# A change to a kernel

A Trainium2 kernel in raw Bass. Each change is traced through the code before it is run; then its result is given, and at the end why.

## The inputs

From the reference program:

~~~python
D_MODEL = 1024
BATCH = 1
SEQ = 1024
DEPTH = 1
PLE_DIM = 256
EPS = 1e-6
GLA_HEADS = 4
GLA_DK = 64
GLA_DV = 128
GLA_RANK = 16
GLA_TAU = 16.0
GLA_CHUNK = 64
GLA_WIDTH = GLA_HEADS * GLA_DV
NSA_HEADS = 8
NSA_KV_HEADS = 2
NSA_GROUP = NSA_HEADS // NSA_KV_HEADS
NSA_DH = 64
NSA_WIDTH = NSA_HEADS * NSA_DH
NSA_KVW = NSA_KV_HEADS * NSA_DH
CMP_LEN = 32
CMP_STRIDE = 16
CMP_HIDDEN = 2 * NSA_DH
SLC_BLOCK = 64
SLC_TOPN = 16
WINDOW = 512
Q_BLOCK = 128
N_BRANCH = 3
ROPE_THETA = 500000.0
ROPE_DIM = NSA_DH // 4
MIX_WIDTH = GLA_WIDTH + NSA_WIDTH
SPLIT_SIZES = [
    GLA_HEADS * GLA_DK,
    GLA_HEADS * GLA_DK,
    GLA_WIDTH,
    GLA_RANK,
    GLA_WIDTH,
    NSA_WIDTH,
    NSA_KVW, NSA_KVW,
    NSA_KVW, NSA_KVW,
    NSA_KVW, NSA_KVW,
    NSA_HEADS * N_BRANCH,
    NSA_WIDTH,
]
IN_WIDTH = int(sum(SPLIT_SIZES))
SPLIT_POINTS = [int(v) for v in np.cumsum(SPLIT_SIZES)[:-1]]
kernel_name = "hymba_gla_nsa_sandwich_ple"
_drawn_inputs = setup_inputs
def setup_inputs(seed: int = 0) -> dict:
    key = jax.random.key(seed)
    ks = jax.random.split(key, 24)
    f32 = jnp.float32
    def nrm(k, shape, scale):
        return jax.random.normal(k, shape, f32) * scale
    def gain(k, shape):
        return 1.0 + 0.01 * jax.random.normal(k, shape, f32)
    L = DEPTH
    return {
        "x": nrm(ks[0], (BATCH, SEQ, D_MODEL), 1.0),
        "p": nrm(ks[1], (DEPTH, BATCH, SEQ, PLE_DIM), 1.0),
        "pre_norm": gain(ks[2], (L, D_MODEL)),
        "w_in": nrm(ks[3], (L, D_MODEL, IN_WIDTH), D_MODEL ** -0.5),
        "gla_a_up": nrm(ks[4], (L, GLA_RANK, GLA_HEADS * GLA_DK), GLA_RANK ** -0.5),
        "gla_a_bias": nrm(ks[5], (L, GLA_HEADS * GLA_DK), 0.1),
        "gla_out_norm": gain(ks[6], (L, GLA_DV)),
        "cmp_pos_k": nrm(ks[7], (L, CMP_LEN, NSA_DH), 0.02),
        "cmp_w1_k": nrm(ks[8], (L, CMP_LEN * NSA_DH, CMP_HIDDEN), (CMP_LEN * NSA_DH) ** -0.5),
        "cmp_w2_k": nrm(ks[9], (L, CMP_HIDDEN, NSA_DH), CMP_HIDDEN ** -0.5),
        "cmp_pos_v": nrm(ks[10], (L, CMP_LEN, NSA_DH), 0.02),
        "cmp_w1_v": nrm(ks[11], (L, CMP_LEN * NSA_DH, CMP_HIDDEN), (CMP_LEN * NSA_DH) ** -0.5),
        "cmp_w2_v": nrm(ks[12], (L, CMP_HIDDEN, NSA_DH), CMP_HIDDEN ** -0.5),
        "w_out": nrm(ks[13], (L, MIX_WIDTH, D_MODEL), MIX_WIDTH ** -0.5),
        "post_norm": gain(ks[14], (L, D_MODEL)),
        "ple_proj": nrm(ks[15], (L, PLE_DIM, D_MODEL), PLE_DIM ** -0.5),
        "ple_gate": nrm(ks[16], (L, D_MODEL, D_MODEL), D_MODEL ** -0.5),
        "ple_norm": gain(ks[17], (L, D_MODEL)),
    }
def setup_inputs(seed=0):
    import zlib
    import numpy as np
    out = dict(_drawn_inputs(seed))
    spreads = {}
    factors = {'pre_norm': 4.432,
     'gla_out_norm': 46.924,
     'cmp_pos_k': 90.107,
     'cmp_pos_v': 157.159,
     'post_norm': 124.55,
     'ple_norm': 200.0,
     'gla_a_bias': 2.776}
    for name, (base, spread) in spreads.items():
        noise = np.random.default_rng([zlib.crc32(name.encode()), seed]).standard_normal(out[name].shape)
        drawn = base * np.exp(spread * noise) if base else spread * noise
        out[name] = __import__('jax').numpy.asarray(drawn.astype(out[name].dtype))
    for name, factor in factors.items():
        out[name] = (out[name] * factor).astype(out[name].dtype)
    return out
~~~

## The kernel

This version passes the check below. Parts that the changes do not touch are left out, as marked.

~~~python
from contextlib import ExitStack
import numpy as np
import concourse.bass as bass
from concourse import mybir
F32 = mybir.dt.float32
F32R = mybir.dt.float32r
BF16 = mybir.dt.bfloat16
U16 = mybir.dt.uint16
U32 = mybir.dt.uint32
ALU = mybir.AluOpType
ACT = mybir.ActivationFunctionType
FREE = mybir.AxisListType.X
P = 128
SEQ, DM = 1024, 1024
NT = SEQ // P
KD = DM // P
EPS = 1e-6
GH, GDK, GDV, RANK = 4, 64, 128, 16
# ... lines 19 to 32 left out
RROWS = 112
# ... lines 34 to 41 left out
def shape_constants():
# ... lines 43 to 69 left out
    for n, z in enumerate(LEVELS):
        g[:, n] = (j // z == t // z) & (j % z < z // 2) & (t % z >= z // 2)
    return c, m, g.reshape(P, -1)
def chunk_plan():
    return [("ag", True, KD, 6, 304), ("gqk", True, KD, 8, 512), ("gv", False, KD, 8, 512),
            ("kv3", False, KD, 8, 512), ("nq", False, KD, 8, 512), ("gz", False, KD, 8, 512),
            ("nzA", True, KD, 4, 512), ("nzB", True, KD, 4, 512),
            ("woA", False, 2 * KD, 8, 512), ("woB", False, 2 * KD, 8, 512),
            ("pgA", False, 2 * KD, 8, 512), ("ppA", False, 2 * (PLE // P), 8, 512),
            ("pgB", False, 2 * KD, 8, 512), ("ppB", False, 2 * (PLE // P), 8, 512)]
def build_program(nc, a):
    chunks = chunk_plan()
    cidx = {c[0]: i for i, c in enumerate(chunks)}
    piece0 = [sum(c[2] for c in chunks[:i]) for i in range(len(chunks) + 1)]
    bank0 = [sum(c[3] for c in chunks[:i]) for i in range(len(chunks) + 1)]
    RAW, SPLIT = 3, 3
# ... lines 86 to 88 left out
    def region(kb):
        at = used[0]
        used[0] += int(kb * 1024)
        return at
    def sb(name, shape, dt, at):
        return nc.alloc_sbuf_tensor_at(name, shape, dt, offset=at)
# ... lines 95 to 97 left out
    R4 = region(22)
# ... lines 99 to 105 left out
    Wh = sb("w_hi", [P, SPLIT, 512], F32R, R2 + 6144)
    Wl = sb("w_lo", [P, SPLIT, 512], F32R, R2 + 12288)
    GQK = sb("gla_qkT", [P, 4, SEQ], F32, R3)
    GV = sb("gla_v", [P, NT, 512], F32, R3 + 16384)
    KSW = sb("rot_keys", [P, NT, 4, DH], F32, R4)
    AG = sb("gate_rank_T", [P, SEQ], F32, R4 + 8192)
    RT = sb("inv_rms_rows", [P, SEQ], F32, R4 + 4096)
    RTZ = sb("inv_rms_rows_again", [P, SEQ], F32, R4 + 16384)
# ... lines 114 to 116 left out
    AGW = sb("rank_w_lo48_hi", [P, KD, RROWS + 256], F32R, R3)
    AGL = sb("rank_w_lo256", [P, KD, 256], F32R, R3 + 11776)
    PW = sb("pos_products", [P, 16, P], F32, R3 + 20480)
    PS_ = sb("pos_sums", [P, 2, P], F32, R3 + 28672)
    SG = sb("sigmoid_tmp", [P, 4, 512], F32, R4 + 8192)
# ... lines 122 to 132 left out
    def sm(name, shape, dt=F32, size=4):
# ... lines 134 to 136 left out
        at = small[0]
        small[0] += (n + 31) // 32 * 32
        assert small[0] <= R8 + int(7.9 * 1024)
        return sb(name, shape, dt, at)
# ... lines 141 to 143 left out
    st2 = sm("stats_gated", [P, 3, 8])
# ... lines 145 to 152 left out
    SU = sm("exp_sum", [P, 4 * 48])
# ... lines 154 to 160 left out
    HCT = sb("cmp_hT", [P, 2, 128], F32, R4)
    SC = sb("cmp_sig", [P, 2, P], F32, R4 + 1024)
    rrow = nc.dram_tensor("inv_rms_row", [1, SEQ], F32, kind="Internal").ap()
    GAU = sb("gla_a_up", [P, 256], F32, R4 + 20480)
    GGN = sb("gla_gain", [P, GDV], F32, R4 + 21504)
    GBI = sb("gla_bias", [P, 2], F32, R4 + 22016)
# ... lines 167 to 169 left out
    GB = sb("gla_b", [P, 2, SEQ], F32, R4 + 12288)
    XB = [sb(f"gla_x{i}", [P, 2, SEQ], F32, at) for i, at in enumerate((R7, R7 + 8192, R6))]
    ATT = sb("gla_att", [P, NT, GH, P], F32, R6 + 16384)
    GM = sb("gla_masks", [P, len(LEVELS), P], F32, R4 + 8192)
    DG = sb("gla_diag", [P, NT, GH], F32, R4 + 20480)
    GBL = sb("gla_decay_last", [P, 2, NT], F32, R4 + 22432)
    KTN = sb("gla_k_dec_tok", [P, NT, 256], F32, R7 + 8192)
    GS = sb("gla_state", [P, NT - 1, 2, P], F32, R4 + 12288)
# ... lines 178 to 183 left out
    PWN = sb("p_win", [P, 2, GRP, WT * P], F32, R4)
    PCM = sb("p_cmp", [P, 2, GRP, 64], F32, R4 + 20480)
# ... lines 186 to 200 left out
    MIX = sb("mixed", [P, NT, DM], F32, R3)
    GPO = sb("post_gain", [P, DM], F32, R4)
    GPL = sb("ple_gain", [P, DM], F32, R4 + 4096)
    TMP = sb("out_tmp", [P, 3, DM], F32, R4 + 8192)
    HTh = sb("hT_hi", [P, KD, SEQ], F32R, R1)
    HTl = sb("hT_lo", [P, KD, SEQ], F32R, R6)
    GATE = sb("ple_gate_e", [P, NT, DM], F32, R3)
# ... lines 208 to 213 stand in the diff
    PSUM = ctx.enter_context(nc.psum_tensor("psum", [P, 8, 512], F32))
    def bank(i):
        return PSUM[:, i, :]
    def sem(name):
        return ctx.enter_context(nc.semaphore(name))
    s_const = sem("const_in")
    s_small = sem("small_in")
# ... lines 221 to 239 left out
    s_xhi = sem("xT_hi_made")
    s_xlo = sem("xT_lo_made")
    s_raw = [sem(f"w_raw_in{i}") for i in range(RAW)]
    s_whi = sem("w_hi_made")
    s_wlo = sem("w_lo_made")
# ... lines 245 to 324 left out
    s_nlo = sem("nsaT_lo")
    s_hss = sem("mix_sumsq")
    s_hr = sem("mix_rms")
    s_hh = sem("h_made")
    s_htr = sem("h_turned")
    s_hhi = sem("hT_hi_made")
    s_hlo = sem("hT_lo_made")
    s_ptr = sem("p_turned")
# ... lines 333 to 338 stand in the diff
    s_tss = sem("last_sumsq")
    s_tr = sem("last_rms")
    s_to = sem("last_normed")
    s_ty = sem("last_gained")
    s_tf = sem("last_tile_made")
    s_oh = sem("h_stored")
    s_acc = sem("out_added")
    s_out = sem("out_stored")
    plain = {"gv", "nq", "woA", "woB"}
    wide = {"woA", "woB", "pgA", "pgB", "ppA", "ppB"}
    def reader(c, b):
        name = chunks[c][0]
        if name in plain:
            return "A" if b % 2 == 0 else "D"
        return "A" if name in ("pgA", "pgB") else "D"
    order = [(c, b) for c in range(len(chunks)) for b in range(chunks[c][3])]
# ... lines 355 to 362 left out
    def wait_chunk_read(eng, c):
        last = {reader(c, b): b for b in range(chunks[c][3])}
        for b in last.values():
            wait_read(eng, c, b)
    piece = [(c, k) for c in range(len(chunks)) for k in range(chunks[c][2])]
    def final_piece(c):
        return chunks[c][2] - (2 if chunks[c][0] in wide else 1)
    def place(c, b):
        col, t = divmod(b, 4)
        return t + 4 * (chunks[c][0][2] == "B"), slice(512 * col, 512 * col + 512)
    used_count = []
    for c, k in piece:
        used_count.append((used_count[-1] if used_count else 0) + (c > 0 and k < final_piece(c)))
    def wait_used(eng, i):
        c, k = piece[i]
        if k < final_piece(c):
            eng.wait_ge(s_wused, used_count[i])
        elif k == chunks[c][2] - 1:
            eng.wait_ge(s_bank, bank0[c + 1])
        else:
            eng.wait_ge(s_bank, bank0[c] + 4)
    def normed(t):
        return TMP[:, t]
    def w_hi(i):
        if i < KD:
# ... lines 388 to 400 stand in the diff
        return AGR[:, i] if i < KD else raw[:, i % RAW]
    def wait_loaded(eng, i):
        if i < KD:
            eng.wait_ge(s_ag[[lo <= i < hi for lo, hi in LOADS].index(True)], 48)
        else:
            eng.wait_ge(s_raw[i % RAW], 16 * ((i - KD) // RAW + 1))
    def turned_parts(u):
        lo, hi = GROUPS[min(u // 4, 2)]
        ks = [2 * (u % 4), 2 * (u % 4) + 1] if u < KD else [u - KD]
        return [(k, lo, hi, bank(3 + u % 5)[:, n * 256:n * 256 + (hi - lo) * P]) for n, k in enumerate(ks)]
# ... lines 411 to 413 left out
    def gla_out(t, h):
        at = t % 2 * 256 + h // 2 * P
        return bank(t // 2 * 2 + h % 2)[:, at:at + P]
# ... lines 417 to 426 left out
    EARLY = 4
# ... lines 428 to 438 left out
    for s, (kv, qt, br) in enumerate(steps):
# ... lines 440 to 443 left out
    for s_, (kv_, qt_, br_) in enumerate(steps):
# ... lines 445 to 473 left out
    def buffer_free(s):
        if s < 6:
            return 0
        late = EARLY <= s // 3 < EARLY + 2 and s % 3 == 1
        return first_unit[s - 5 + late]
# ... lines 479 to 487 left out
    def attention_timeline():
        ops, after = {}, {}
# ... lines 490 to 518 left out
        for u, (kind, _, half) in enumerate(stacks):
            before = [v for v in range(u) if stack_bank[v] == stack_bank[u]]
            late = 16 if u >= soon else 0
            ops["stack_turn", u] = "P", {"q": 600, "k": 600, "c": 450}[kind], late
# ... lines 523 to 527 left out
            ops["stack_hi", u] = "A", {"q": 1200, "k": 600, "c": 280}[kind], late
            after["stack_hi", u] = [("stack_turn", u)]
            ops["stack_lo", u] = "V", {"q": 1390, "k": 690, "c": 290}[kind], late
            after["stack_lo", u] = [("stack_hi", u)]
            if kind == "k":
                pair = stacks[u][1]
                n = 2 * half + pair
                ops["even_keys", n] = "S", 1350, late
                after["even_keys", n] = [("stack_lo", u)]
                ops["even_in", n] = f"even keys {n}", 2700, late
                after["even_in", n] = [("even_keys", n)]
                ops["odd_keys", n] = "S", 650, late
                after["odd_keys", n] = [("even_in", n)]
                ops["odd_in", n] = f"odd keys {n}", 2200, late
                after["odd_in", n] = [("odd_keys", n)]
        for s, step in enumerate(steps):
# ... lines 544 to 570 left out
        for u, (s, i) in enumerate(units):
            j = s // 3
            few = steps[s][2] == 0
            if not few:
                ops["scale", u] = "G", 1038, s
                after["scale", u] = [("gates", s)]
            ops["turn", u] = "P", 380 if few else 600, s
            after["turn", u] = [("cscale", s) if few else ("scale", u), ("low", u - TRING), ("stack_lo", soon - 1)]
# ... lines 579 to 607 left out
        for n in range(2):
            ops["wo_load", n] = "S", 380, 60
            after["wo_load", n] = [("stack_turn", len(stacks) - 1)]
            ops["wo_in", n] = f"first output piece {n}", 2600, 60
# ... lines 612 to 618 left out
        kinds = ["z_turn", "z_hi", "z_lo", "wo_load", "wo_hi", "wo_lo", "wo_mm", "gla_rms", "gla_gate", "values", "half", "output", "gated", "low", "high", "turn", "gate", "gates", "cmax", "cexp", "csub", "cmask", "clow", "cscale", "scale",
# ... lines 620 to 624 left out
        after = {op: [d for d in after[op] if d in ops] for op in ops}
# ... lines 626 to 637 left out
        def lay(backwards, rank, weight):
# ... lines 639 to 644 left out
            while heads:
                best = None
                for kind, op in heads.items():
# ... lines 648 to 650 left out
                    at = max(free.get(eng, 0) - overlap.get(eng, 0), ready[op])
                    key = at + weight * rank[op], at
                    if best is None or key < best[0]:
                        best = key, kind
                (_, at), kind = best
                op = heads.pop(kind)
                eng = ops[op][0]
                free[eng] = end[op] = at + ops[op][1]
# ... lines 659 to 687 left out
    def _(sp):
# ... lines 689 to 693 left out
        def load_rank_pieces(n):
            lo, hi = LOADS[n]
            rows, w = slice(lo * P, hi * P), a["w_in"][0]
            for at, col, size in ((0, NG_, 32), (32, GA, RANK), (48, NKC, 256)):
                sp.dma_start(AGR[:, lo:hi, at:at + size],
                             w[rows, col:col + size].rearrange("(k p) c -> p k c", p=P)).then_inc(s_ag[n], 16)
        def load_piece(i):
            c, k = piece[i]
            name = chunks[c][0]
            if i >= KD + RAW:
                sp.wait_ge(s_wlo, i - RAW + 1)
# ... lines 705 to 709 left out
            if name[:2] in ("wo", "pg", "pp"):
                w = {"wo": a["w_out"], "pg": a["ple_gate"], "pp": a["ple_proj"]}[name[:2]][0]
# ... lines 712 to 739 left out
        sp.wait_ge(s_wlo, KD)
        for n, (w1, w2, pe) in enumerate((("cmp_w1_k", "cmp_w2_k", "cmp_pos_k"),
# ... lines 742 to 748 left out
        for i in range(KD + RAW, piece0[cidx["nzB"]] + RAW):
            load_piece(i)
            if i == piece0[cidx["gqk"]] + 6:
                sp.wait_ge(s_rt, 2)
                sp.dma_start(rrow, RT[0:1, :]).then_inc(s_rst, 16)
            if i == piece0[cidx["nzA"]] + 5:
# ... lines 755 to 757 left out
            if i == piece0[cidx["gv"]] + 4:
# ... lines 759 to 761 left out
        for kind, n in timeline:
            if kind == "load":
                load_piece(piece0[cidx["nzB"]] + n)
            elif kind == "wo_load":
                sp.wait_ge(s_qtr, len(stacks))
                load_piece(piece0[cidx["woA"]] + n)
            elif kind == "masks":
                sp.wait_ge(s_qtr, stacks.index(("q", 3, 0)) + 1)
                sp.dma_start(MK[:], a["masks"]).then_inc(s_mk, 16)
            elif kind == "even_keys":
                even_keys(n % 2, n // 2)
# ... lines 773 to 780 stand in the diff
            elif 0 < n <= NT:
                sp.dma_start(H[:, n - 1], a["x"][0, (n - 1) * P:n * P, :]).then_inc(s_h, 16)
            elif n == NT + 1:
                sp.dma_start(GPO[:], a["post_norm"][0].partition_broadcast(P)).then_inc(s_gn, 16)
                sp.dma_start(GPL[:], a["ple_norm"][0].partition_broadcast(P)).then_inc(s_gn, 16)
        for t in (4, 5):
            sp.wait_ge(s_hh, t + 1)
            sp.dma_start(a["out"][0, t * P:(t + 1) * P, :], H[:, t]).then_inc(s_oh, 16)
# ... lines 789 to 799 left out
    def _(pe):
        pe.wait_ge(s_const, 32)
        def turn_x(u):
            if u >= 5:
                pe.wait_ge(s_xlo, u - 4)
# ... lines 805 to 809 left out
        def project_rank(group, k):
            lo, hi = GROUPS[group]
            pe.wait_ge(s_wlo, k + 1)
            pe.wait_ge(s_xlo, 4 * group + k // 2 + 1 if group < 2 else 2 * KD)
# ... lines 814 to 822 left out
            for m in (1, 2):
                wh = AGW[:, k, RROWS + P * (m - 1):RROWS + P * m]
                wl = AGL[:, k, P * (m - 1):P * m]
                pe.matmul(out(m, P), wh, xh, start=first, stop=False)
                pe.matmul(out(m, P), wh, xl, start=False, stop=False)
                mm = pe.matmul(out(m, P), wl, xh, start=False, stop=last)
# ... lines 829 to 868 left out
        def project(name, tokens, ready=None, begin=0, first_order=None, between={}):
            c = cidx[name]
            _, moving, kt, banks, _ = chunks[c]
            cuts = [(m * P, (m + 1) * P) for m in range(4)]
            for k in range(kt):
                i = piece0[c] + k
                pe.wait_ge(s_wlo, i + 1)
                wh, wl = w_hi(i), w_lo(i)
                kk, col = divmod(k, 2) if name in wide else (k, 0)
                first, final = kk == 0, k >= final_piece(c)
                xh, xl = tokens(kk)
                for b in range(4 * col, 4 * col + 4) if name in wide else range(banks):
# ... lines 881 to 884 left out
                    elif first and c > 0 and b < chunks[c - 1][3]:
                        wait_read(pe, c - 1, b)
                    if moving:
                        lo, hi = cuts[b if name in gate_bank else b // 2]
                        ts = slice(0, 512) if name in gate_bank else slice(b % 2 * 512, b % 2 * 512 + 512)
                        ops = ((wh[:, lo:hi], xh[:, ts]), (wh[:, lo:hi], xl[:, ts]), (wl[:, lo:hi], xh[:, ts]))
                        out = bank(gate_bank[name][b] if name in gate_bank else b)[0:hi - lo, :]
                    else:
                        t = place(c, b)[0] if name in wide else b
                        ts = slice(t * P, t * P + P)
                        ops = ((xh[:, ts], wh), (xh[:, ts], wl), (xl[:, ts], wh))
                        out = bank(b)
                    for n, (lhs, rhs) in enumerate(ops):
# ... lines 898 to 918 left out
        def diagonal(t):
# ... lines 920 to 922 left out
            for ct in range(2):
                at = t * GH + 2 * ct
                mm = pe.matmul(bank(7)[:, at:at + 64], QKP[:, ct, t * P:(t + 1) * P],
# ... lines 926 to 977 left out
        def decay_level(lev, chunk):
# ... lines 979 to 981 left out
            for half in range(2):
# ... lines 983 to 987 left out
                for i in range(4):
                    t = 4 * half + i
                    for ct in range(2):
                        for par in range(2):
                            r, at = slice(64 * par, 64 * par + 64), (2 * i + ct) * 64
# ... lines 993 to 995 left out
                            mm = pe.matmul(bank(level_bank(lev, half, par))[0:m, at:at + 64], own[:, 0:m], later,
# ... lines 997 to 1051 left out
        def gate_piece(k):
            c = cidx["nzB"]
            i = piece0[c] + k
            pe.wait_ge(s_wlo, i + 1)
            wh, wl = Wh[:, i % SPLIT], Wl[:, i % SPLIT]
            for b in range(4):
                at = gate_bank["nzB"][b]
                if k == 0 and at in gate_bank["nzA"]:
                    wait_read(pe, cidx["nzA"], gate_bank["nzA"].index(at))
                elif k == 0:
                    pe.wait_ge(s_oge, gla_out_read(at))
                out, cols = bank(at), slice(b * P, (b + 1) * P)
                pe.matmul(out, wh[:, cols], XTh[:, k, 512:1024], start=(k == 0), stop=False)
                pe.matmul(out, wh[:, cols], XTl[:, k, 512:1024], start=False, stop=False)
                mm = pe.matmul(out, wl[:, cols], XTh[:, k, 512:1024], start=False, stop=False)
            mm.then_inc(s_wused, 1)
        def gate_end(b):
            c = cidx["nzB"]
            out, cols = bank(gate_bank["nzB"][b]), slice(b * P, (b + 1) * P)
            for k in range(WHOLE, KD):
                i = piece0[c] + k
                if b == 0:
                    pe.wait_ge(s_wlo, i + 1)
                wh, wl = Wh[:, i % SPLIT], Wl[:, i % SPLIT]
                pe.matmul(out, wh[:, cols], XTh[:, k, 512:1024], start=False, stop=False)
                pe.matmul(out, wh[:, cols], XTl[:, k, 512:1024], start=False, stop=False)
                mm = pe.matmul(out, wl[:, cols], XTh[:, k, 512:1024], start=False, stop=(k == KD - 1))
# ... lines 1079 to 1142 left out
        def turn(u):
# ... lines 1144 to 1155 left out
            else:
                for g in range(GRP):
                    at = head_column(g)
                    mm = pe.transpose(out[:, at:at + P], probs(s)[:, g, i * P:i * P + P], ident)
# ... lines 1160 to 1222 left out
        project("woA", mixed(0), output_bank)
        pe.wait_ge(s_pin, 16)
        for u in range(4):
            wait_read(pe, cidx["woA"], 4 + u)
# ... lines 1227 to 1230 left out
        project("woB", mixed(1), lambda b: pe.wait_ge(s_pplo, b - 3) if b >= 4 else wait_read(pe, cidx["woA"], b))
        def turn_h(group):
            pe.wait_ge(s_hh, 4 * group + 4)
# ... lines 1234 to 1244 left out
        def turned_p(k):
            return pTh[:, k], pTl[:, k]
        turn_h(0)
        project("pgA", turned_h(0), lambda b: pe.wait_ge(s_hlo, b + 1))
        turn_h(1)
        project("ppA", turned_p, lambda b: pe.wait_ge(s_hlo, KD + b + 1))
        project("pgB", turned_h(1))
        c = cidx["ppB"]
        for t in range(4):
            for half, kk in ((0, 0), (0, 1), (1, 0), (1, 1)):
# ... lines 1255 to 1265 stand in the diff
    def _(act):
        chain = [0]
        def link(ins):
            chain[0] += 1
            ins.then_inc(s_a, 1)
            act.wait_ge(s_a, chain[0])
        act.wait_ge(s_const, 32)
        act.activation(first_table[:], CT[:, C_ONE:C_ONE + 2], ACT.Copy)
        def split_hi(i):
# ... lines 1275 to 1281 stand in the diff
        def take_hi(u):
            act.wait_ge(s_xtr, u + 1)
            for k, lo, hi, ps in turned_parts(u):
                ins = act.activation(XTh[:, k, lo * P:hi * P], ps, ACT.Copy, scale=gpre[:, k:k + 1])
            ins.then_inc(s_xhi, 1)
        def sum_squares(t):
            act.wait_ge(s_x[t], 16)
            link(act.activation(DUMP[:, 0], XN[:, t], ACT.Square, accum_out=st[:, 0, t:t + 1]))
# ... lines 1290 to 1302 left out
        for k in range(SPLIT):
            split_hi(KD + k)
        for half in range(2):
            act.wait_ge(s_rrow, half + 1)
            act.activation(RT[:, half * 512:half * 512 + 512], bank(6 + half), ACT.Copy).then_inc(s_rt, 1)
        def read_out(c, banks=None):
            name = chunks[c][0]
            for b in banks or range(chunks[c][3]):
                ps, done = bank(b), bank0[c] + b + 1
                mine = reader(c, b) == "A"
                out = None
                if name in plain and mine:
                    act.wait_ge(s_bank, done)
                    scale = st[:, 2, b:b + 1] if name in ("gv", "nq") else 1.0
                    if name == "gv":
                        out = GV[:, b]
                    elif name == "nq":
                        act.wait_ge(s_kdec, 1)
                        out = NQ[:, b].rearrange("p h d -> p (h d)")
                    else:
                        t, cols = place(c, b)
                        out = MIX[:, t, cols]
                    act.activation(out, ps, ACT.Copy, scale=scale).then_inc(s_eva, 1)
                elif name == "kv3":
                    act.wait_ge(s_bank, done)
                    v = ps.rearrange("p (r w c) -> p r w c", r=2, w=2)
                    act.activation(KSW[:, b].rearrange("p (r c) d -> p r (c d)", r=2), v[:, :, 0], ACT.Copy,
                                   scale=st[:, 2, b:b + 1])
                    act.activation(VS[:, b, :, :, 0:DH], v[:, :, 1].rearrange("p r (c d) -> p r c d", c=2),
                                   ACT.Copy, scale=st[:, 2, b:b + 1]).then_inc(s_vhi, 1)
                elif name == "gz":
                    act.wait_ge(s_bank, done)
                    if b >= 2:
                        wait_read(act, c, b - 2)
                    else:
                        act.wait_ge(s_cp, 2 * len(LEVELS))
                    act.activation(SG[:, b % 2], ps, ACT.Sigmoid, scale=st[:, 2, b:b + 1]).then_inc(s_sig, 1)
                elif name == "nzA":
                    gate_sigmoid(0, b)
                elif name in ("pgA", "pgB"):
                    act.wait_ge(s_bank, done)
                    t, cols = place(c, b)
                    act.activation(GATE[:, t, cols], ps, ACT.Sigmoid).then_inc(s_eva, 1)
# ... lines 1346 to 1353 left out
        def softplus(n):
# ... lines 1355 to 1359 left out
            if n == 1:
                act.activation(GLS[:], GLS[:], ACT.Exp, scale=-1.0).then_inc(s_soft, 1)
            else:
                act.activation(GLS[:], GLS[:], ACT.Ln, bias=1.0).then_inc(s_sp, 1)
        def decay_exponents(lev):
            z, x = LEVELS[lev], XB[lev % 3]
            act.wait_ge(s_dec_d, lev + 1)
            act.activation(halves(x, z, True), halves(x, z, True), ACT.Exp, scale=-1.0 / 16)
            act.activation(halves(x, z, False), halves(x, z, False), ACT.Exp, scale=1.0 / 16).then_inc(s_dec_e, 1)
        def decays_from_start():
            act.wait_ge(s_lv, 10)
            act.activation(XB[1][:], GB[:], ACT.Exp, scale=1.0 / 16).then_inc(s_dec_t, 1)
            act.activation(GBL[:], GB[:].rearrange("p c (t j) -> p c t j", j=P)[:, :, :, P - 1], ACT.Exp,
                           scale=1.0 / 16)
        def decays_to_end():
            act.wait_ge(s_ddk, 1)
            act.activation(XB[2][:], XB[2][:], ACT.Exp, scale=1.0 / 16).then_inc(s_dec_t, 1)
        def keys_to_tokens():
            act.wait_ge(s_qdec, 1)
            for w in range(4):
                act.wait_ge(s_kt, w + 1)
                act.activation(KTN[:, 2 * w:2 * w + 2].rearrange("p t c -> p (t c)"), bank(w),
                               ACT.Copy).then_inc(s_ktn, 1)
        def gla_outputs():
            for t in range(NT):
                act.wait_ge(s_o, t // 2 * 2 + 2)
                act.activation(GV[:, t].rearrange("p (c r v) -> p c r v", c=2, r=2), gla_out_tile(t),
                               ACT.Copy).then_inc(s_oge, 1)
# ... lines 1388 to 1395 left out
        def split_chunk(name, between, start=0):
            c = cidx[name]
            for k in range(start, chunks[c][2]):
                split_hi(piece0[c] + k)
                for job in between.get(k, ()):
                    job()
        split_chunk("gqk", {}, start=SPLIT)
        split_hi(piece0[cidx["gv"]])
        split_hi(piece0[cidx["gv"]] + 1)
        softplus(0)
        act.wait_ge(s_cb, 1)
        act.activation(CB[:], bank(7)[:, 0:2], ACT.Copy).then_inc(s_cbr, 1)
# ... lines 1408 to 1418 left out
        for par in range(2):
            r = slice(64 * par, 64 * par + NCMP)
            ins = act.activation(VC[r, :, par, 0:DH], bank(5)[r, 0:P].rearrange("p (c d) -> p c d", c=2), ACT.Copy)
# ... lines 1422 to 1425 left out
        split_chunk("kv3", {1: [lambda: read_out(cidx["gv"])], 4: [lambda: decay_exponents(3)],
                            5: [lambda: decay_exponents(4)], 6: [lambda: decay_exponents(5)]})
        split_chunk("nq", {1: [lambda: read_out(cidx["kv3"])], 3: [lambda: decay_exponents(6)],
                           4: [decays_from_start], 5: [decays_to_end]})
        split_chunk("gz", {1: [lambda: read_out(cidx["nq"]), keys_to_tokens]})
        split_chunk("nzA", {1: [lambda: read_out(cidx["gz"]), gla_outputs],
# ... lines 1432 to 1435 left out
        split_hi(piece0[cidx["nzB"]])
        split_hi(piece0[cidx["nzB"]] + 1)
        read_out(cidx["nzA"])
        def stack_hi(u):
# ... lines 1440 to 1442 left out
            if kind == "q":
                for par in range(2):
                    ins = act.activation(QS[0:64, 2 * h + par, cols], ps[64 * par:64 * par + 64], ACT.Copy)
            elif kind == "k":
                ins = act.activation(k_hi(2 * h + 1)[:, cols], ps, ACT.Copy)
            else:
                ins = act.activation(KC1[:, :, 0:NCMP], ps[:, 0:P].rearrange("p (c j) -> p c j", c=2)[:, :, 0:NCMP],
                                     ACT.Copy)
            ins.then_inc(s_qhi, 1)
        def exponent(n):
# ... lines 1453 to 1456 left out
            act.activation(probs(s)[:, g, 0:nk], probs(s)[:, g, 0:nk], ACT.Exp, bias=NM[:, n:n + 1],
                           scale=-1.0, accum_out=SU[:, n:n + 1]).then_inc(s_exp, 1)
        def compressed_low(s):
# ... lines 1460 to 1466 left out
            act.activation(probs(s)[:, :, 0:NCMP], low, ACT.Copy).then_inc(s_clow, 1)
        def compressed_exponent(s):
            act.wait_ge(s_csub, compressed_count(s))
            x = probs(s)[:, :, 0:NCMP]
            act.activation(x, x, ACT.Exp, scale=-1.0).then_inc(s_cexp, 1)
        def tile_hi(u):
# ... lines 1473 to 1477 left out
            elif u < 3:
                act.wait_ge(s_wlo, piece0[cidx["nzB"] + 1])
            else:
                act.wait_ge(s_bank, bank0[cidx["nzB"] + 1])
            act.activation(PTh[:, u % 4, 0:w], bank(4 + u % TRING)[:, 0:w], ACT.Copy).then_inc(s_phi, 1)
        def output_half(j):
# ... lines 1484 to 1486 left out
            act.activation(OB[:], bank(6 + j % ORING)[64:128], ACT.Copy).then_inc(s_ob, 1)
        def z_hi(u):
            act.wait_ge(s_mtr, u + 1)
            act.activation(MGh[:, u % 4, u // 4 * 512:u // 4 * 512 + 512], bank(u % 4), ACT.Copy).then_inc(s_mhi, 1)
        for kind, n in timeline:
            if kind == "z_hi":
                z_hi(n)
            elif kind == "wo_hi":
                split_hi(piece0[cidx["woA"]] + n)
# ... lines 1496 to 1505 left out
            elif kind == "gate_hi":
                split_hi(piece0[cidx["nzB"]] + n)
            elif kind == "gate_sig":
                for b in range(4):
                    gate_sigmoid(1, b)
            elif kind == "stack_hi":
                stack_hi(n)
        def squares(x, t, total, done):
            act.activation(SQ[:, t % 2], x[:, t], ACT.Square, accum_out=total[:, 0, t:t + 1]).then_inc(done, 1)
# ... lines 1515 to 1521 stand in the diff
        def turn_p():
            for u in range(4):
                act.wait_ge(s_ptr, u + 1)
                act.activation(pTh[:, u // 2, u % 2 * 512:u % 2 * 512 + 512], bank(4 + u),
                               ACT.Copy).then_inc(s_pphi, 1)
        def mix_squares(group):
            wait_chunk_read(act, cidx["wo" + "AB"[group]])
            for t in range(4 * group, 4 * group + 4):
                squares(MIX, t, st, s_hss)
        def turn_h(group):
            for k in range(KD):
                act.wait_ge(s_htr, KD * group + k + 1)
                act.activation(HTh[:, k, 512 * group:512 * group + 512], bank(k), ACT.Copy).then_inc(s_hhi, 1)
        def gate_squares():
            for t in range(4):
                wait_read(act, cidx["ppA"], 4 + t)
                squares(GATE, t, st2, s_ess)
        def split_nsa():
            act.wait_ge(s_nend, 2 * NT)
            for m in range(4):
                if m == 2:
                    wait_used(act, piece0[cidx["woA"]] + 1)
                act.activation(MNh[:, m], NZ[:, m], ACT.Copy).then_inc(s_nhi, 1)
        output_work("woA", {3: [split_nsa]}, start=2)
# ... lines 1546 to 1555 stand in the diff
                if t >= 2:
# ... lines 1557 to 1562 stand in the diff
            pool.tensor_scalar(mean_eps, total, 1.0 / n, EPS, ALU.mult, ALU.add).then_inc(s_mean, 1)
            mean_count[0] += 1
            pool.wait_ge(s_mean, mean_count[0])
            pool.tensor_tensor(out, mean_eps, CT[:, C_HALF:C_HALF + 1].to_broadcast([P, width]),
                               ALU.pow).then_inc(done, 1)
        mean_count = [0]
        pool.wait_ge(s_const, 32)
        def x_rms(group):
            ts = slice(4 * group, 4 * group + 4)
            pool.wait_ge(s_a, sum(t < ts.stop for t in SUM_ACT))
            pool.wait_ge(s_ssq_d, sum(t < ts.stop for t in SUM_DVE))
            inverse_rms(st[:, 1, ts], st[:, 2, ts], st[:, 0, ts], DM, 4, s_rms)
        def split_lo(i):
            c, k = piece[i]
            w = chunks[c][4]
            pool.wait_ge(s_whi, i + 1)
            if i < KD:
                pool.tensor_tensor(AGW[:, i, 0:48], AGR[:, i, 0:48], AGW[:, i, RHI:RROWS].bitcast(F32), ALU.subtract)
                pool.tensor_tensor(AGL[:, i], AGR[:, i, 48:304], AGW[:, i, RROWS:].bitcast(F32),
                                   ALU.subtract).then_inc(s_wlo, 1)
                return
            pool.tensor_tensor(w_lo(i)[:, 0:w], w_in(i)[:, 0:w],
                               w_hi(i)[:, 0:w].bitcast(F32), ALU.subtract).then_inc(s_wlo, 1)
# ... lines 1586 to 1590 left out
        def gla_rms(half):
            ts = slice(4 * GH * half, 4 * GH * half + 4 * GH)
            pool.wait_ge(s_og, 4 * half + 4)
            inverse_rms(GSS[:, 1, ts], GSS[:, 2, ts], GSS[:, 0, ts], GDV, 4 * GH, s_orms)
# ... lines 1595 to 1602 left out
        for i in range(piece0[cidx["nzB"]] + 2):
# ... lines 1604 to 1607 left out
            c, k = piece[i]
            if (chunks[c][0], k) in decayed:
                decay_keys(decayed[chunks[c][0], k])
            if chunks[c][0] == "nzA" and k == 3:
# ... lines 1612 to 1623 left out
        def compressed_less_max(s):
            x = probs(s)[:, :, 0:NCMP]
            pool.wait_ge(s_csum, compressed_count(s))
            pool.tensor_tensor(x, x, NM[:, GRP * s:GRP * s + GRP].unsqueeze(2).to_broadcast([P, GRP, NCMP]),
                               ALU.subtract).then_inc(s_csub, 1)
# ... lines 1629 to 1651 left out
        for kind, n in timeline:
            if kind == "gate_lo":
                split_lo(piece0[cidx["nzB"]] + n)
            elif kind == "wo_lo":
                split_lo(piece0[cidx["woA"]] + n)
# ... lines 1657 to 1666 left out
            elif kind == "csub":
                compressed_less_max(n)
            elif kind == "gated":
                gated_output(n)
            elif kind == "gates":
                gates(n)
            elif kind == "cscale":
# ... lines 1674 to 1681 stand in the diff
                    pool.wait_ge(total, n)
                    ts = slice(n - 4, n)
                    inverse_rms(stats[:, 1, ts], stats[:, 2, ts], stats[:, 0, ts], DM, 4, done)
        def last_rms(t):
            ts = slice(4 + t, 5 + t)
            pool.wait_ge(s_tss, 2 * t + 2)
            pool.tensor_scalar(st2[:, 1, ts], st2[:, 0, ts], st2[:, 1, ts], EPS, ALU.add, ALU.add).then_inc(s_mean, 1)
            mean_count[0] += 1
            pool.wait_ge(s_mean, mean_count[0])
            pool.tensor_tensor(st2[:, 2, ts], st2[:, 1, ts], CT[:, C_HALF:C_HALF + 1], ALU.pow).then_inc(s_tr, 1)
        def add_last(t):
# ... lines 1693 to 1699 stand in the diff
        add_last(1)
        last_rms(3)
    @block.vector
    def _(dve):
        chain = [0]
        def link(ins):
            chain[0] += 1
# ... lines 1707 to 1716 left out
        def take_lo(u):
            dve.wait_ge(s_xhi, u + 1)
            for k, lo, hi, ps in turned_parts(u):
                cols = slice(lo * P, hi * P)
                ins = dve.scalar_tensor_tensor(XTl[:, k, cols], ps, gpre[:, k:k + 1], XTh[:, k, cols].bitcast(F32),
                                               ALU.mult, ALU.subtract)
            ins.then_inc(s_xlo, 1)
# ... lines 1724 to 1741 left out
        def read_out(c, banks=None):
            name = chunks[c][0]
            for b in banks or range(chunks[c][3]):
# ... lines 1745 to 1761 left out
                elif name == "kv3":
                    dve.wait_ge(s_vhi, b + 1)
                    v = ps.rearrange("p (r w c) -> p r w c", r=2, w=2)[:, :, 1]
                    for r in range(2):
                        ins = dve.scalar_tensor_tensor(VS[:, b, r, :, DH:P], v[:, r].rearrange("p (c d) -> p c d", c=2),
                                                       st[:, 2, b:b + 1], VS[:, b, r, :, 0:DH].bitcast(F32),
                                                       ALU.mult, ALU.subtract)
# ... lines 1769 to 1789 left out
                elif name in ("ppA", "ppB"):
                    dve.wait_ge(s_bank, done)
                    t, cols = place(c, b)
                    g = GATE[:, t, cols]
                    dve.tensor_tensor(g, ps, g, ALU.mult).then_inc(s_evd, 1)
        def rotate(x, cos, sin, n, tmp):
# ... lines 1796 to 1810 left out
            dve.tensor_tensor(x1, x1, t2, ALU.subtract)
# ... lines 1812 to 1822 left out
        def level_diff(lev):
# ... lines 1824 to 1827 left out
            dve.tensor_tensor(x[:].rearrange("p c (n z) -> p (c n) z", z=z), b2,
                              b2[:, :, z // 2 - 1:z // 2].to_broadcast([P, 2 * SEQ // z, z]),
                              ALU.subtract).then_inc(s_dec_d, 1)
# ... lines 1831 to 1850 left out
        read_out(cidx["ag"], range(3))
        raise_rank(0)
        read_out(cidx["ag"], range(3, 6))
# ... lines 1854 to 1861 left out
        read_out(cidx["gqk"])
# ... lines 1863 to 1877 left out
        for par in range(2):
            r = slice(64 * par, 64 * par + NCMP)
            ins = dve.tensor_tensor(VC[r, :, par, DH:P], bank(5)[r, 0:P].rearrange("p (c d) -> p c d", c=2),
                                    VC[r, :, par, 0:DH].bitcast(F32), ALU.subtract)
# ... lines 1882 to 1885 left out
        link(dve.scalar_tensor_tensor(GLZ[:], GLZ[:], 0.0, GLS[:], ALU.min, ALU.subtract))
        one = CT[:, C_ONE:C_ONE + 1].to_broadcast([P, P])
        for ct in range(2):
            for t in range(NT):
                ts = slice(t * P, (t + 1) * P)
                ins = dve.tensor_tensor_scan(GB[:, ct, ts], one, GLZ[:, ct, ts], 0.0, ALU.mult, ALU.add)
# ... lines 1892 to 1904 left out
        read_out(cidx["gv"])
# ... lines 1906 to 1912 left out
        read_out(cidx["kv3"])
# ... lines 1914 to 1918 left out
        dve.tensor_tensor(XB[2][:].rearrange("p c (t j) -> p (c t) j", j=P),
                          b3[:, :, P - 1:P].to_broadcast([P, 2 * NT, P]), b3, ALU.subtract).then_inc(s_ddk, 1)
# ... lines 1921 to 1929 left out
        read_out(cidx["nq"])
# ... lines 1931 to 1944 left out
        read_out(cidx["gz"])
# ... lines 1946 to 1968 left out
        def stack_lo(u):
# ... lines 1970 to 1972 left out
            if kind == "q":
                for par in range(2):
                    ins = dve.tensor_tensor(QS[64:128, 2 * h + par, cols], ps[64 * par:64 * par + 64],
                                            QS[0:64, 2 * h + par, cols].bitcast(F32), ALU.subtract)
            elif kind == "k":
                ins = dve.tensor_tensor(k_lo(2 * h + 1)[:, cols], ps, k_hi(2 * h + 1)[:, cols].bitcast(F32), ALU.subtract)
            else:
                for kc in (KC1, KC2):
                    dve.memset(kc[:, :, NCMP:NCMP + 1].bitcast(F32), 0.0)
                ins = dve.tensor_tensor(KC2[:, :, 0:NCMP],
                                        ps[:, 0:P].rearrange("p (c j) -> p c j", c=2)[:, :, 0:NCMP],
                                        KC1[:, :, 0:NCMP].bitcast(F32), ALU.subtract)
# ... lines 1985 to 2027 left out
        def tile_lo(u):
# ... lines 2029 to 2033 left out
            dve.tensor_tensor(PTl[:, u % 4, 0:w], bank(4 + u % TRING)[:, 0:w], PTh[:, u % 4, 0:w].bitcast(F32),
                              ALU.subtract).then_inc(s_plo, 1)
# ... lines 2036 to 2049 left out
        def z_lo(u):
            cols = slice(u // 4 * 512, u // 4 * 512 + 512)
            dve.wait_ge(s_mhi, u + 1)
            dve.tensor_tensor(MGl[:, u % 4, cols], bank(u % 4), MGh[:, u % 4, cols].bitcast(F32),
                              ALU.subtract).then_inc(s_mlo, 1)
# ... lines 2055 to 2071 left out
        for m in range(4):
            dve.wait_ge(s_nhi, m + 1)
            dve.tensor_tensor(MNl[:, m], NZ[:, m], MNh[:, m].bitcast(F32), ALU.subtract).then_inc(s_nlo, 1)
        def add_normed(x, t, stats, gain, done):
            link(dve.scalar_tensor_tensor(TMP[:, t % 3], x[:, t], stats[:, 2, t:t + 1], gain[:],
                                          ALU.mult, ALU.mult))
            dve.tensor_tensor(H[:, t], H[:, t], TMP[:, t % 3], ALU.add).then_inc(done, 1)
        def make_h(group):
            dve.wait_ge(s_hr, group + 1)
            for t in range(4 * group, 4 * group + 4):
                add_normed(MIX, t, st, GPO, s_hh)
        def turn_h(group):
            for k in range(KD):
                cols = slice(group * 512, group * 512 + 512)
                dve.wait_ge(s_hhi, KD * group + k + 1)
                dve.tensor_tensor(HTl[:, k, cols], bank(k), HTh[:, k, cols].bitcast(F32),
                                  ALU.subtract).then_inc(s_hlo, 1)
        read_out(cidx["woA"])
        for u in range(4):
            cols = slice(u % 2 * 512, u % 2 * 512 + 512)
            dve.wait_ge(s_pphi, u + 1)
            dve.tensor_tensor(pTl[:, u // 2, cols], bank(4 + u), pTh[:, u // 2, cols].bitcast(F32),
                              ALU.subtract).then_inc(s_pplo, 1)
# ... lines 2095 to 2097 left out
        read_out(cidx["woB"])
        turn_h(0)
        make_h(1)
        turn_h(1)
        read_out(cidx["ppA"])
        dve.wait_ge(s_er, 1)
        for t in range(4):
            add_normed(GATE, t, st2, GPL, s_eo)
        def last_e(t, half):
            cols = slice(512 * half, 512 * half + 512)
# ... lines 2108 to 2121 stand in the diff
                cols = slice(512 * half, 512 * half + 512)
                dve.scalar_tensor_tensor(H[:, 4 + t, cols], y[:, cols], st2[:, 2, 4 + t:5 + t], H[:, 4 + t, cols],
                                         ALU.mult, ALU.add).then_inc(s_tf, 1)
        dve.wait_ge(s_eo, 4)
# ... lines 2126 to 2133 stand in the diff
_INS = ["x", "p", "pre_norm", "w_in", "gla_a_up", "gla_a_bias", "gla_out_norm", "cmp_pos_k", "cmp_w1_k",
        "cmp_w2_k", "cmp_pos_v", "cmp_w1_v", "cmp_w2_v", "w_out", "post_norm", "ple_proj", "ple_gate",
        "ple_norm"]
def kernel(**inputs):
    import numpy as _np
    import concourse.bacc as _bacc
    from concourse import mybir as _mybir
    from concourse.bass_utils import run_bass_kernel_spmd as _run
# ... lines 2142 to 2152 left out
~~~

## The check

Each version is built for the chip and then run in the instruction-level simulator with its race detector on. The run must end, and the outputs must be finite and agree with the reference within bounds. A version can fail by a data race, a semaphore race, a deadlock, NaN or inf, wrong values, a read of memory that it has not written, or a refusal by the build. The simulator fills memory that was never written with NaN and refuses most reads of bytes that still belong to an earlier tile.

## Change 1, to the kernel above

~~~diff
--- before.py
+++ after.py
@@ -208,6 +208,7 @@
     SQ = sb("squares", [P, 2, DM], F32, R5 + 8192)
     PR = sb("p_tok", [P, NT, PLE], F32, R5)
     WX = sb("w_last", [P, 2, 2, 512], F32R, R5)
+    WXR = [sb(f"w_last_raw{j}", [P, 512], F32, at) for j, at in enumerate((R4 + 20480, R4))]
     YL = sb("gained_last", [P, DM], F32, R4)
     pTh = sb("pT_ple_hi", [P, 2, SEQ], F32R, R7)
     pTl = sb("pT_ple_lo", [P, 2, SEQ], F32R, R7 + 8192)
@@ -333,6 +334,10 @@
     s_pphi = sem("p_hi_made")
     s_pplo = sem("p_lo_made")
     s_ess = sem("e_sumsq")
+    s_lastraw = sem("w_last_raw_in")
+    s_lasthi = sem("w_last_hi_made")
+    s_lastlo = sem("w_last_lo_made")
+    s_yg = sem("last_e_gained")
     s_er = sem("e_rms")
     s_eo = sem("out_made")
     s_te = sem("last_e_made")
@@ -388,13 +393,11 @@
             return AGW[:, i, RHI:]
         if 0 <= i - piece0[cidx["woA"]] < 2:
             return WEh[i - piece0[cidx["woA"]]][:]
-        late = i - (len(piece) - 2)
-        return Wh[:, i % SPLIT] if late < 0 else WX[:, late, 0]
+        return Wh[:, i % SPLIT]
     def w_lo(i):
         if 0 <= i - piece0[cidx["woA"]] < 2:
             return WEl[i - piece0[cidx["woA"]]][:]
-        late = i - (len(piece) - 2)
-        return Wl[:, i % SPLIT] if late < 0 else WX[:, late, 1]
+        return Wl[:, i % SPLIT]
     def w_in(i):
         if 0 <= i - piece0[cidx["woA"]] < 2:
             return WE[i - piece0[cidx["woA"]]][:]
@@ -773,8 +776,12 @@
             elif kind == "odd_keys":
                 odd_keys(n % 2, n // 2)
         sp.wait_ge(s_pv, len(units))
-        for i in range(piece0[cidx["woA"]] + 2, len(piece)):
+        for i in range(piece0[cidx["woA"]] + 2, len(piece) - 2):
             load_piece(i)
+            if i == piece0[cidx["pgB"]] + 4:
+                sp.wait_ge(s_hh, NT)
+                for j in range(2):
+                    sp.dma_start(WXR[j][:], a["ple_proj"][0, P:2 * P, 512 * j:512 * j + 512]).then_inc(s_lastraw, 16)
             n = i - piece0[cidx["woA"]] - RAW
             if n == 0:
                 sp.dma_start(PR[:], a["p"][0, 0].rearrange("(t p) d -> p t d", p=P)).then_inc(s_pin, 16)
@@ -1255,11 +1262,16 @@
                 i, b = piece0[c] + 2 * kk + half, 4 * half + t
                 if kk == 0:
                     wait_read(pe, cidx["pgB"], b)
-                pe.wait_ge(s_wlo, i + 1)
+                if kk:
+                    pe.wait_ge(s_lastlo, 2)
+                    wh, wl = WX[:, half, 0], WX[:, half, 1]
+                else:
+                    pe.wait_ge(s_wlo, i + 1)
+                    wh, wl = w_hi(i), w_lo(i)
                 ts = slice((4 + t) * P, (5 + t) * P)
-                pe.matmul(bank(b), pTh[:, kk, ts], w_hi(i), start=(kk == 0), stop=False)
-                pe.matmul(bank(b), pTh[:, kk, ts], w_lo(i), start=False, stop=False)
-                mm = pe.matmul(bank(b), pTl[:, kk, ts], w_hi(i), start=False, stop=(kk == 1))
+                pe.matmul(bank(b), pTh[:, kk, ts], wh, start=(kk == 0), stop=False)
+                pe.matmul(bank(b), pTh[:, kk, ts], wl, start=False, stop=False)
+                mm = pe.matmul(bank(b), pTl[:, kk, ts], wh, start=False, stop=(kk == 1))
                 if kk == 1:
                     mm.then_inc(s_bank, 1)
     @block.scalar
@@ -1275,7 +1287,7 @@
             c, k = piece[i]
             w = chunks[c][4]
             wait_loaded(act, i)
-            if i >= KD + SPLIT and i < len(piece) - 2 and not 0 <= i - piece0[cidx["woA"]] < 2:
+            if i >= KD + SPLIT and not 0 <= i - piece0[cidx["woA"]] < 2:
                 own = 0 <= i - SPLIT - piece0[cidx["woA"]] < 2
                 wait_used(act, i - SPLIT - 2 * own)
             act.activation(w_hi(i)[:, 0:w], w_in(i)[:, 0:w], ACT.Copy).then_inc(s_whi, 1)
@@ -1515,7 +1527,7 @@
             act.wait_ge(done, t + 1)
         def output_work(name, between, start=0):
             c = cidx[name]
-            for k in range(start, chunks[c][2]):
+            for k in range(start, chunks[c][2] - 2 * (name == "ppB")):
                 split_hi(piece0[c] + k)
                 for job in between.get(k, ()):
                     job()
@@ -1546,10 +1558,14 @@
         output_work("woB", {1: [lambda: read_out(cidx["woA"]), turn_p], 3: [lambda: mix_squares(0)]})
         output_work("pgA", {1: [lambda: read_out(cidx["woB"]), lambda: turn_h(0)], 3: [lambda: mix_squares(1)]})
         output_work("ppA", {1: [lambda: read_out(cidx["pgA"]), lambda: turn_h(1)]})
-        output_work("pgB", {3: [gate_squares]})
-        output_work("ppB", {2: [lambda: read_out(cidx["pgB"], range(4))]})
-        read_out(cidx["pgB"], range(4, 8))
-        for t in range(4):
+        def split_last():
+            act.wait_ge(s_lastraw, 32)
+            for j in range(2):
+                act.activation(WX[:, j, 0], WXR[j][:], ACT.Copy).then_inc(s_lasthi, 1)
+        output_work("pgB", {3: [gate_squares], 8: [split_last]})
+        output_work("ppB", {})
+        read_out(cidx["pgB"])
+        def last_squares(t):
             for half in range(2):
                 cols = slice(512 * half, 512 * half + 512)
                 act.wait_ge(s_te, 2 * t + half + 1)
@@ -1557,6 +1573,16 @@
                     act.wait_ge(s_tss, 2 * t + half - 3)
                 act.activation(SQ[:, t % 2, cols], GATE[:, 4 + t, cols], ACT.Square, scale=DM ** -0.5,
                                accum_out=st2[:, half, 4 + t:5 + t]).then_inc(s_tss, 1)
+        def scale_last(t):
+            act.wait_ge(s_tr, t + 1)
+            act.wait_ge(s_yg, 2 * t + 2)
+            act.activation(normed(t)[:], normed(t)[:], ACT.Copy, scale=st2[:, 2, 4 + t:5 + t]).then_inc(s_to, 1)
+        last_squares(0)
+        last_squares(1)
+        scale_last(0)
+        last_squares(2)
+        scale_last(1)
+        last_squares(3)
     @block.gpsimd
     def _(pool):
         def inverse_rms(mean_eps, out, total, n, width, done):
@@ -1674,8 +1700,13 @@
                 compressed_scale(n)
             elif kind == "scale":
                 scale_pool(n)
-        for i in range(piece0[cidx["woA"]] + 2, len(piece)):
+        for i in range(piece0[cidx["woA"]] + 2, len(piece) - 2):
             split_lo(i)
+            if i == piece0[cidx["pgB"]] + 8:
+                for j in range(2):
+                    pool.wait_ge(s_lasthi, j + 1)
+                    pool.tensor_tensor(WX[:, j, 1], WXR[j][:], WX[:, j, 0].bitcast(F32),
+                                       ALU.subtract).then_inc(s_lastlo, 1)
             for name, stats, total, n, done in (("woB", st, s_hss, 4, s_hr), ("pgA", st, s_hss, 8, s_hr),
                                                 ("pgB", st2, s_ess, 4, s_er)):
                 if i == piece0[cidx[name]] + 5:
@@ -1693,7 +1724,15 @@
             pool.wait_ge(s_to, t + 1)
             pool.wait_ge(s_oh, 16 * 2)
             pool.dma_start(a["out"][0, (4 + t) * P:(5 + t) * P, :], normed(t)[:], accum_op=ALU.add).then_inc(s_acc, 16)
+        def gain_last(t, half):
+            cols = slice(512 * half, 512 * half + 512)
+            pool.wait_ge(s_te, 2 * t + half + 1)
+            pool.tensor_tensor(normed(t)[:, cols], GATE[:, 4 + t, cols], GPL[:, cols], ALU.mult).then_inc(s_yg, 1)
+        gain_last(0, 0)
+        gain_last(0, 1)
         last_rms(0)
+        gain_last(1, 0)
+        gain_last(1, 1)
         last_rms(1)
         add_last(0)
         last_rms(2)
@@ -2108,14 +2147,12 @@
             dve.wait_ge(s_bank, bank0[cidx["ppB"]] + 2 * t + half + 1)
             g = GATE[:, 4 + t, cols]
             dve.tensor_tensor(g, bank(4 * half + t), g, ALU.mult).then_inc(s_te, 1)
-        def last_out(t):
-            dve.wait_ge(s_tr, t + 1)
-            dve.scalar_tensor_tensor(normed(t)[:], GATE[:, 4 + t], st2[:, 2, 4 + t:5 + t], GPL[:],
-                                     ALU.mult, ALU.mult).then_inc(s_to, 1)
-        def last_tile(t):
+        def last_gained(t):
             y = (TMP[:, 2], YL[:])[t - 2]
             dve.wait_ge(s_te, 2 * t + 2)
             dve.tensor_tensor(y, GATE[:, 4 + t], GPL[:], ALU.mult).then_inc(s_ty, 1)
+        def last_tile(t):
+            y = (TMP[:, 2], YL[:])[t - 2]
             dve.wait_ge(s_ty, t - 1)
             dve.wait_ge(s_tr, t + 1)
             for half in range(2):
@@ -2126,8 +2163,9 @@
         for t in range(4):
             last_e(t, 0)
             last_e(t, 1)
-            if t in (1, 2):
-                last_out(t - 1)
+            if t == 2:
+                last_gained(2)
+        last_gained(3)
         last_tile(2)
         last_tile(3)
     ctx.close()
~~~

### Trace

1. The diff, hunk by hunk.
- Buffers: `WXR` is two `[P, 512]` F32 tiles (2048 bytes each) at R4+20480 and at R4.
- Semaphores: `s_lastraw`, `s_lasthi`, `s_lastlo`, `s_yg`.
- `w_hi`/`w_lo`: the `WX` case for the last two pieces goes.
- SP: stops two pieces early. After piece pgB+4 it waits `s_hh` and loads `WXR`.
- PE ppB: kk=1 takes `WX` under `s_lastlo`; kk=0 keeps `w_hi(i)`.
- ACT `split_hi`: one guard clause removed. `output_work` for ppB runs k=0,1.
- ACT tail: `split_last`, undivided `read_out(pgB)`, `last_squares`, `scale_last`.
- Pool: loop two shorter, `WX` low parts, `gain_last`.
- DVE: `last_out` removed, `last_tile` divided into `last_gained` and `last_tile`.

2. Space. R4 is `region(22)`, 22528 bytes. `WXR[0]` covers 20480 to 22528, exactly the end. `TMP` is 3*4096 bytes from 8192, ending at 20480. `WXR[1]` covers 0 to 2048, inside `GPO` (0 to 4096) and `YL` (0 to 4096), and clear of `GPL` (4096 to 8192). So `WXR[0]` touches no printed late tile, and `WXR[1]` shares with `GPO` and `YL`.

3. Does the `WXR[1]` load overwrite `GPO` while it is needed? SP does `sp.wait_ge(s_hh, NT)`, 8. `s_hh` rises on the H add in `add_normed`, after the linked multiply that reads `gain`. `make_h(1)` gives counts 5 to 8, so all eight reads of `GPO` are finished. The later `add_normed(GATE, ...)` uses `GPL`. Closed by the `s_hh` wait.

4. Old tenants under `WXR[0]`: `PCM` is 2*4*64*4 = 2048 bytes at R4+20480, read by the attention turns. SP passed `sp.wait_ge(s_pv, len(units))` before the whole loop. Lines 186 to 200 are left out and may name other tiles; no printed late tile is there.

5. Can SP's new wait hang? It needs `make_h(1)`: `s_hr` 2, from Pool after piece pgA+5, from `s_hss` 8, from ACT at pgA k=3. DVE reaches `make_h(1)` after `turn_h(0)`, fed by ACT at pgA k=1. All use pieces loaded before pgB+4, where SP's `load_piece` itself waits `s_wlo` for pgB+2. ACT's `split_last` comes after splitting pgB+8. Pieces pgB+5 to pgB+8 are loaded after the two DMAs are issued, and nothing before SP's wait needs `split_last`. No cycle.

6. `s_lastraw`: two DMAs of 16, one wait for 32. The Trainium skill, on DMA semaphores, warns that with two DMAs sharing one semaphore an intermediate value proves nothing. Here only the full total is awaited, so both have landed. Closed.

7. `WX` is 2*2*512*4 = 8192 bytes at R5, over `PR` (8*256*4 = 8192). `PR` is read by PE's p turns, and ACT's `turn_p` waited for `s_ptr` up to 4 before pgB. ACT writes `WX[:, j, 0]`; Pool waits `s_lasthi` j+1 before writing `WX[:, j, 1]`. `SQ` starts at R5+8192, apart. PE waits `s_lastlo` 2, so both high and low parts exist under that name.

8. Right weights? ppB k=2 and 3 have `divmod(k, 2)` = (1,0) and (1,1): rows P to 2P, columns 0 and 512. `WXR[j]` loads exactly `P:2 * P, 512 * j`. PE uses `WX[:, half]`, with bank `4 * half + t`. Accumulation still starts at kk=0 and stops at kk=1. Values agree.

9. Ring counts. ppB k=0 waits on pgB k=13, below `final_piece` 14, hence `s_wused`; k=1 waits on pgB k=14, hence `s_bank` at bank0+4. PE's pgB produces both without later ACT work: ACT has split all 16 pgB pieces by then. `s_wlo` now ends two short; the printed waits reach at most ppB k=1 plus 1. The two held slots in `Wh` see no later split.

10. Does moving all of `read_out(pgB)` after ppB k=1 starve PE? PE's first ppB matmul waits for read bank 0 and `s_wlo`. ACT needs pgB's bank counts only, which PE has incremented before ppB starts. The read order 0 to 7 keeps `s_eva` order. Closed.

11. Pool's `gain_last(0, 0)` writes `TMP[:, 0]`. Is the old content still read? `add_normed` for GATE t=3 used `TMP[:, 0]`. DVE passes `dve.wait_ge(s_eo, 4)` before any `last_e`, and Pool waits `s_te` 1, 2. For t=1 it waits 3, 4, and `TMP[:, 1]` is covered the same way. `s_te` rises only in the order of `last_e`, so 2t+half+1 identifies the tile half. `GPL` was already consumed by DVE before that, so its arrival is ordered if DVE's wait on `s_gn` exists; that line is left out, yet DVE's own reads need it. All operands are SBUF, legal for GpSimd.

12. `scale_last(t)` works in place on `TMP[:, t]`, waiting `s_tr` t+1 (the st2 value, Pool) and `s_yg` 2t+2 (both halves). t=0: 1 and 2; t=1: 2 and 4. The Trainium skill calls the GpSimd queue strict FIFO but warns that its cores are not barriered; the semaphore counts whole instructions, and Pool's `last_rms(0)` waits `s_tss` and `s_mean` between the pairs, so the count of 2 cannot be met by t=1's halves. The product e*gain*rms equals the removed `last_out`. `s_to` rises once per t, by ACT alone; `add_last` waits t+1. Closed.

13. Deadlock in the tail, run in order.
- ACT squares 0 (s_te 1,2) and 1 (s_te 3,4), giving `s_tss` 4.
- Pool gains 0, rms 0 (`s_tss` 2), gains 1, rms 1 (`s_tss` 4), giving `s_tr` 2 and `s_yg` 4.
- ACT scale 0 sets `s_to` 1; Pool `add_last(0)` goes. ACT squares 2 set `s_tss` 6; Pool rms 2 goes.
- ACT scale 1 sets `s_to` 2; Pool `add_last(1)`; ACT squares 3 set `s_tss` 8; rms 3.
- DVE's `last_e` needs only PE. `last_tile(2)` needs `s_tr` 3, `last_tile(3)` needs 4.
Each is produced; no cycle.

14. `SQ` reuse: squares 2 and 3 wait `s_tss` 2t+half-3, that is 1, 2, 3, 4, the earlier writes of the same halves. Accumulator columns 4+t are separate from the columns that `scale_last` reads.

15. DVE `last_gained(3)` writes `YL` over `WXR[1]`. Are ACT's and Pool's reads over? DVE has finished waiting for ppB's eighth `s_bank`, which PE gives only after `s_lastlo` 2, that is after Pool read `WXR[1]`, itself after ACT's `s_lasthi` 2. Ordered. `last_gained(2)` writes `TMP[:, 2]`, last read before `s_eo` 4. `s_ty` reaches 1, then 2, as `last_tile` expects.

16. Weighing. No fault follows from the printed lines. The riskiest new access is `WXR[1]` laid over `GPO` and `YL`; it is closed before by `sp.wait_ge(s_hh, NT)` and after by `pe.wait_ge(s_lastlo, 2)` with DVE's `s_bank` wait. Residual risk lies in left-out tile addresses and in the final stores. The forecast is a pass.

Verdict before the run: it passes the check (chance of passing: 88 in 100).

### Result

The version passed the check. It also gave the right result on a Trainium2 chip.

## Why change 1 passed

A near version failed with a data race:

~~~text
RaceCondition: Single-core race (core 0)
READ(w_last_143) without proper synchronization with prior op WRITE(w_last_143) which is Activation instruction #673, but this READ is only synchronized with Activation instructions through #672.
Prior Instruction I-7525 : ACT Activation wait:S[w_last_raw_in]>=32 out=[dt.float32r@w_last_143_set:[[2048, 128], [1, 512]]] in=[dt.float32@w_last_raw0_144_set:[[512, 128], [1, 512]], 0, 1, 0] func=ActivationFunctionType.Copy  update:S[w_last_hi_made]++1
[cut]
~~~

From that version to this one:

~~~diff
--- before.py
+++ after.py
@@ -335,7 +335,7 @@
     s_pplo = sem("p_lo_made")
     s_ess = sem("e_sumsq")
-    s_xraw = sem("w_last_raw_in")
-    s_xhi = sem("w_last_hi_made")
-    s_xlo = sem("w_last_lo_made")
+    s_lastraw = sem("w_last_raw_in")
+    s_lasthi = sem("w_last_hi_made")
+    s_lastlo = sem("w_last_lo_made")
     s_yg = sem("last_e_gained")
     s_er = sem("e_rms")
@@ -782,5 +782,5 @@
                 sp.wait_ge(s_hh, NT)
                 for j in range(2):
-                    sp.dma_start(WXR[j][:], a["ple_proj"][0, P:2 * P, 512 * j:512 * j + 512]).then_inc(s_xraw, 16)
+                    sp.dma_start(WXR[j][:], a["ple_proj"][0, P:2 * P, 512 * j:512 * j + 512]).then_inc(s_lastraw, 16)
             n = i - piece0[cidx["woA"]] - RAW
             if n == 0:
@@ -1264,5 +1264,5 @@
                     wait_read(pe, cidx["pgB"], b)
                 if kk:
-                    pe.wait_ge(s_xlo, 2)
+                    pe.wait_ge(s_lastlo, 2)
                     wh, wl = WX[:, half, 0], WX[:, half, 1]
                 else:
@@ -1560,7 +1560,7 @@
         output_work("ppA", {1: [lambda: read_out(cidx["pgA"]), lambda: turn_h(1)]})
         def split_last():
-            act.wait_ge(s_xraw, 32)
+            act.wait_ge(s_lastraw, 32)
             for j in range(2):
-                act.activation(WX[:, j, 0], WXR[j][:], ACT.Copy).then_inc(s_xhi, 1)
+                act.activation(WX[:, j, 0], WXR[j][:], ACT.Copy).then_inc(s_lasthi, 1)
         output_work("pgB", {3: [gate_squares], 8: [split_last]})
         output_work("ppB", {})
@@ -1705,7 +1705,7 @@
             if i == piece0[cidx["pgB"]] + 8:
                 for j in range(2):
-                    pool.wait_ge(s_xhi, j + 1)
+                    pool.wait_ge(s_lasthi, j + 1)
                     pool.tensor_tensor(WX[:, j, 1], WXR[j][:], WX[:, j, 0].bitcast(F32),
-                                       ALU.subtract).then_inc(s_xlo, 1)
+                                       ALU.subtract).then_inc(s_lastlo, 1)
             for name, stats, total, n, done in (("woB", st, s_hss, 4, s_hr), ("pgA", st, s_hss, 8, s_hr),
                                                 ("pgB", st2, s_ess, 4, s_er)):
~~~

The riskiest place is `WX`: ACT writes the high part, Pool reads it, and PE reads both parts. `pool.wait_ge(s_lasthi, j + 1)` orders Pool only because `s_lasthi` is a name of its own, incremented by `split_last` alone. PE relies on `s_lastlo` in the same way.

The near version called these semaphores `s_xhi` and `s_xlo`, names that the kernel already binds with `s_xhi = sem("xT_hi_made")` and `s_xlo = sem("xT_lo_made")`. The second assignment rebinds both before the engine blocks run. `take_hi` and `take_lo` then increment the last-weight semaphores. `project_rank` waits for `s_xlo` up to `2 * KD`, 16, so the later waits for 1 and 2 were already met.

The message fits. Its write reads `w_last_raw0` and increments `w_last_hi_made`, which is the j=0 copy, Activation #673. The reader is likely Pool's subtraction. `split_lo` of piece pgB+8 orders Pool behind the `s_whi` copy just before `split_last`, which matches "through #672".

The rule comes from the code: a threshold proves a write only if no earlier increments can meet it. The race itself comes from the message.

The trace in hindsight. The forecast was right. Step 7 decided it, with step 15 for reuse of the raw tile. Step 7 took for granted that `s_lasthi` and `s_lastlo` have no other incrementers; the new names were never compared with the existing ones, which is where the near version broke.

One false step: step 5, "`load_piece` itself waits `s_wlo` for pgB+2". With i = pgB+4 and RAW = 3, the awaited count is piece0+2, which proves piece pgB+1. The conclusion stands.

Step 4 rested partly on the left-out tile addresses, and step 11 on an unprinted `s_gn` wait. The result settles both for the check, along with the final stores. The chip's right result is reported separately.

To carry over. When a change adds semaphores to a long kernel function, search for each new Python name among the existing bindings. A rebound name sends older increments to the new semaphore and lets its waits pass early.
